# A change to a kernel

A Trainium2 kernel in raw Bass. Each change is traced through the code before it is run; then its result is given, and at the end why.

## The inputs

From the reference program:

~~~python
D_MODEL = 1024
BATCH = 1
SEQ = 1024
DEPTH = 2
NSA_HEADS = 8
NSA_KV_HEADS = 2
NSA_GROUP = NSA_HEADS // NSA_KV_HEADS
NSA_HEAD_DIM = 64
NSA_BRANCHES = 3
CMP_BLOCK = 32
CMP_STRIDE = 16
CMP_HIDDEN = 128
SEL_BLOCK = 64
SEL_TOPN = 8
WINDOW = 512
NSA_Q_BLOCK = 64
FORCE_BONUS = 1000.0
GLA_HEADS = 4
GLA_DK = 64
GLA_DV = 128
GLA_GATE_RANK = 16
GLA_TAU = 16.0
GLA_CHUNK = 64
MLA_HEADS = 16
MLA_NOPE = 64
MLA_ROPE = 32
MLA_V = 64
MLA_Q_LORA = 384
MLA_KV_LORA = 256
ROPE_THETA = 10000.0
ATTN_Q_BLOCK = 128
NORM_EPS = 1e-5
NEG_INF = -1e30
DEEPNORM_ALPHA = (2 * DEPTH) ** 0.25
DEEPNORM_BETA = (8 * DEPTH) ** -0.25
N_EVEN = (DEPTH + 1) // 2
N_ODD = DEPTH // 2
NSA_Q_W = NSA_HEADS * NSA_HEAD_DIM
NSA_KV_W = NSA_BRANCHES * 2 * NSA_KV_HEADS * NSA_HEAD_DIM
NSA_GATE_W = NSA_BRANCHES * NSA_HEADS
GLA_QK_W = GLA_HEADS * GLA_DK
GLA_V_W = GLA_HEADS * GLA_DV
EVEN_SPLITS = (NSA_Q_W, NSA_KV_W, NSA_GATE_W, NSA_Q_W, GLA_QK_W, GLA_QK_W, GLA_V_W, GLA_GATE_RANK, GLA_V_W)
def setup_inputs(seed: int = 0) -> dict:
    key = jax.random.key(seed)
    ks = jax.random.split(key, 19)
    def nrm(k, shape, scale):
        return jax.random.normal(k, shape, jnp.float32) * scale
    E, O = N_EVEN, N_ODD
    return {
        "x": nrm(ks[0], (BATCH, SEQ, D_MODEL), 1.0),
        "e_w_in": nrm(ks[1], (E, D_MODEL, EVEN_IN_W), D_MODEL ** -0.5),
        "e_cmp_pe": nrm(ks[2], (E, 2, CMP_BLOCK, NSA_HEAD_DIM), 0.02),
        "e_cmp_w1": nrm(ks[3], (E, 2, CMP_BLOCK * NSA_HEAD_DIM, CMP_HIDDEN), (CMP_BLOCK * NSA_HEAD_DIM) ** -0.5),
        "e_cmp_w2": nrm(ks[4], (E, 2, CMP_HIDDEN, NSA_HEAD_DIM), CMP_HIDDEN ** -0.5),
        "e_gla_w_gate": nrm(ks[5], (E, GLA_GATE_RANK, GLA_QK_W), GLA_GATE_RANK ** -0.5),
        "e_gla_b_gate": nrm(ks[6], (E, GLA_QK_W), 0.1),
        "e_gla_norm": 1.0 + nrm(ks[7], (E, GLA_DV), 0.02),
        "e_w_out": nrm(ks[8], (E, EVEN_OUT_W, D_MODEL), EVEN_OUT_W ** -0.5 * DEEPNORM_BETA),
        "e_ln_g": 1.0 + nrm(ks[9], (E, D_MODEL), 0.02),
        "e_ln_b": nrm(ks[10], (E, D_MODEL), 0.02),
        "o_w_in": nrm(ks[11], (O, D_MODEL, ODD_IN_W), D_MODEL ** -0.5),
        "o_q_norm": 1.0 + nrm(ks[12], (O, MLA_Q_LORA), 0.02),
        "o_w_uq": nrm(ks[13], (O, MLA_Q_LORA, MLA_HEADS * (MLA_NOPE + MLA_ROPE)), MLA_Q_LORA ** -0.5),
        "o_kv_norm": 1.0 + nrm(ks[14], (O, MLA_KV_LORA), 0.02),
        "o_w_ukv": nrm(ks[15], (O, MLA_KV_LORA, MLA_HEADS * (MLA_NOPE + MLA_V)), MLA_KV_LORA ** -0.5),
        "o_w_out": nrm(ks[16], (O, MLA_Z_W, D_MODEL), MLA_Z_W ** -0.5 * DEEPNORM_BETA),
        "o_ln_g": 1.0 + nrm(ks[17], (O, D_MODEL), 0.02),
        "o_ln_b": nrm(ks[18], (O, D_MODEL), 0.02),
    }
def setup_inputs(seed=0):
    import zlib
    import numpy as np
    out = dict(_drawn_inputs(seed))
    spreads = {}
    factors = {'e_cmp_pe': 8.0,
     'e_gla_w_gate': 3.61,
     'e_gla_b_gate': 8.0,
     'e_gla_norm': 8.0,
     'e_ln_g': 2.85,
     'e_ln_b': 2.861,
     'o_q_norm': 8.0,
     'o_kv_norm': 8.0,
     'o_ln_g': 2.877,
     'o_ln_b': 2.903}
    for name, (base, spread) in spreads.items():
        noise = np.random.default_rng([zlib.crc32(name.encode()), seed]).standard_normal(out[name].shape)
        drawn = base * np.exp(spread * noise) if base else spread * noise
        out[name] = __import__('jax').numpy.asarray(drawn.astype(out[name].dtype))
    for name, factor in factors.items():
        out[name] = (out[name] * factor).astype(out[name].dtype)
    return out
~~~

## The kernel

This version passes the check below. Parts that the changes do not touch are left out, as marked.

~~~python
from contextlib import ExitStack
import numpy as np
import concourse.bass as bass
from concourse import mybir
F32 = mybir.dt.float32
F32R = mybir.dt.float32r
BF16 = mybir.dt.bfloat16
ALU = mybir.AluOpType
ACT = mybir.ActivationFunctionType
AX = mybir.AxisListType
P = 128
SEQ = 1024
DM = 1024
TT = SEQ // P
KT = DM // P
CW = 512
# ... lines 17 to 35 left out
def positive_wait(eng, sem, value):
    if isinstance(value, int) and value <= 0:
        return
    eng.wait_ge(sem, value)
# ... lines 40 to 59 left out
    def sb(self, name, shape, dt=F32):
        return self.ctx.enter_context(self.nc.sbuf_tensor(f"{self.tag}_{name}", shape, dt))
# ... lines 62 to 67 left out
def project(core, tag, w_dram, runs, xh, xl, x_raw_dram=None):
    nc = core.nc
    sp = Space(nc, tag)
# ... lines 71 to 91 left out
        before = None
# ... lines 93 to 120 left out
    with nc.Block(f"{tag}_blk") as block:
# ... lines 122 to 138 left out
                for t in range(TT):
                    sync.wait_ge(silu_ready, 8 * silu_at[c] + t + 1)
                    sync.dma_start(run["silu"](t), so[:, t % 4, :]).then_inc(spilled[t % 4], 16)
            each_chunk(sync, load, spill)
            if silu_at:
                for s in range(4):
                    sync.wait_ge(spilled[s], 16 * (TT // 4) * len(silu_at))
        @block.scalar
        def _(act):
            def hi(run, c, i, ks):
                w = run["width"]
                for k in ks:
                    if with_x(c):
                        act.wait_ge(x_in[k % 2], 16 * (k // 2 + 1))
                        nc.scalar.activation(xh[:, k, :], xraw[:, k % 2, :], ACT.Copy).then_inc(xh_ready, 1)
                    act.wait_ge(raw_in[k % RAW], 16 * (c * (KT // RAW) + k // RAW + 1))
                    wait_split_slot(act, c, k)
                    nc.scalar.activation(wh[:, k % WR, 0:w], raw[:, k % RAW, 0:w], ACT.Copy).then_inc(hi_ready, 1)
            def silus(run, c):
                for t in range(TT):
                    act.wait_ge(acc_ready, 8 * c + t + 1)
                    positive_wait(act, spilled[t % 4], 16 * (2 * silu_at[c] + t // 4))
                    nc.scalar.activation(so[:, t % 4, :], ps[:, t, :], ACT.Silu).then_inc(silu_ready, 1)
            each_chunk(act, hi, silus)
        @block.gpsimd
        def _(pool):
            def lo(run, c, i, ks):
                w = run["width"]
                for k in ks:
                    pool.wait_ge(hi_ready, 8 * c + k + 1)
                    nc.gpsimd.tensor_tensor(wl[:, k % WR, 0:w], raw[:, k % RAW, 0:w],
                                            wh[:, k % WR, 0:w].bitcast(F32), ALU.subtract).then_inc(lo_ready, 1)
            each_chunk(pool, lo)
        @block.tensor
        def _(pe):
            def chunk(run, c, i, ks):
                w = run["width"]
                for k in ks:
                    slot = k % WR
                    pe.wait_ge(lo_ready, 8 * c + k + 1)
                    if with_x(c):
                        pe.wait_ge(xl_ready, k + 1)
                    for t in range(TT):
                        if k == 0:
                            wait_bank(pe, c, t)
                        if run["kind"] == "ch":
                            ct, th = t // 2, t % 2
                            ws = (wh[:, slot, ct * P:(ct + 1) * P], wl[:, slot, ct * P:(ct + 1) * P])
                            xs = (xh[:, k, th * CW:(th + 1) * CW], xl[:, k, th * CW:(th + 1) * CW])
                            last = mm3(pe, ps[:, t, :], ws, xs, k == 0, k == KT - 1)
                        else:
                            xs = (xh[:, k, t * P:(t + 1) * P], xl[:, k, t * P:(t + 1) * P])
                            ws = (wh[:, slot, 0:w], wl[:, slot, 0:w])
                            last = mm3(pe, ps[:, t, 0:w], xs, ws, k == 0, k == KT - 1)
                        if k == KT - 1:
                            last.then_inc(acc_ready, 1)
                    if k < KT - 1:
                        last.then_inc(slice_used, 1)
            each_chunk(pe, chunk)
        @block.vector
        def _(dve):
            def x_lo(run, c, i, ks):
                if with_x(c):
                    for k in ks:
                        dve.wait_ge(xh_ready, k + 1)
                        nc.vector.tensor_tensor(xl[:, k, :], xraw[:, k % 2, :], xh[:, k, :].bitcast(F32),
                                                ALU.subtract).then_inc(xl_ready, 1)
                if "silu" not in run and KT - 1 in ks:
                    for t in range(TT):
                        dve.wait_ge(acc_ready, 8 * c + t + 1)
                        dst, src = run["move"](ps, i, t)
                        nc.vector.tensor_copy(dst, src).then_inc(bank_free, 1)
            each_chunk(dve, x_lo)
    sp.close()
def gla(core, ch, mix, gv, og_dram, gate_dram):
    nc, d = core.nc, core.d
    sp = Space(nc, "gla")
    wg = sp.sb("w_gate", [17, 2 * P])
    ident = sp.sb("ident", [P, P])
    trisuf = sp.sb("tri_suffix", [P, 2 * P])
# ... lines 219 to 227 stand in the diff
    qd = sp.sb("q_d", [P, 2, 2, P])
    kd = sp.sb("k_d", [P, 2, GLA_H, P])
    kk = sp.sb("k_k", [P, 2, 2, P])
    kks = sp.sb("k_k_tok", [P, 2, 2 * P])
    cmask = sp.sb("causal", [P, GLA_H, GC], mybir.dt.int32)
    atm = sp.sb("a_t_masked", [P, 2, GLA_H, GC])
    st = sp.sb("state", [P, 3, 2, 2 * P])
    sq = sp.sb("square", [P, P])
    ss = sp.sb("sum_sq", [P, 2, GLA_H])
    var = sp.sb("var", [P, 2, GLA_H])
    rstd = sp.sb("rstd", [P, 2, GLA_H])
    gz = sp.sb("silu_gz", [P, 2, CW])
    on = sp.sb("o_norm", [P, 2, CW])
    og = sp.sb("o_gated", [P, 2, CW])
    p_ga = sp.ps("ga_pre", [P, CW])
    p_b = sp.ps("cums", [P, 2, 2 * P])
    p_kk = sp.ps("kk_tok", [P, CW])
    p_a = sp.ps("a_t", [P, 2 * GLA_H, GC])[:, 0:GLA_H, :]
    p_o = [sp.ps(f"o{i}", [P, GLA_H, P]) for i in range(2)]
    p_u = [sp.ps(f"upd{i}", [P, 2, 2 * P]) for i in range(2)]
    S = lambda n: core.sem(f"gla_{n}")
    consts_in, gz_in = S("consts_in"), [S("gz_in0"), S("gz_in1")]
# ... lines 250 to 255 stand in the diff
    o_ready, upd_ready, state_ready = S("o_ready"), S("upd_ready"), S("state_ready")
    ss_ready, var_ready, rstd_ready = S("ss_ready"), S("var_ready"), S("rstd_ready")
    on_ready, og_ready = S("on_ready"), S("og_ready")
    og_out = [S("og_out0"), S("og_out1")]
    sq_done = S("sq_done")
    with nc.Block("gla_blk") as block:
        @block.sync
        def _(sync):
            sync.dma_start(wg[:, :], d["gla_wg"]).then_inc(consts_in, 16)
            sync.dma_start(ident[:, :], d["ident"]).then_inc(consts_in, 16)
            sync.dma_start(trisuf[:, :], d["tri_suffix"]).then_inc(consts_in, 16)
            sync.dma_start(gn[:, :], d["gla_norm"]).then_inc(consts_in, 16)
            sync.dma_start(cmask[:, :, :], d["gla_causal"]).then_inc(consts_in, 16)
            for i in range(2):
                sync.dma_start(gz[:, i, :], gate_dram[i, :, CW:2 * CW]).then_inc(gz_in[i], 16)
            for i in range(TT):
                sync.wait_ge(og_ready, i + 1)
                sync.dma_start(og_dram[i, :, :], og[:, i % 2, :]).then_inc(og_out[i % 2], 16)
                if i + 2 < TT:
                    sync.dma_start(gz[:, i % 2, :], gate_dram[i + 2, :, CW:2 * CW]).then_inc(gz_in[i % 2], 16)
            for s in range(2):
                sync.wait_ge(og_out[s], 16 * (TT // 2))
        @block.gpsimd
        def _(pool):
            nc.gpsimd.memset(ga_t[:, :], 1.0).then_inc(ones_ready, 1)
            nc.gpsimd.memset(neg_half[:, :], -0.5).then_inc(half_ready, 1)
            nc.gpsimd.memset(st[:, :, :, :], 0.0).then_inc(st_zero, 1)
            nc.gpsimd.memset(kd[:, :, :, :], 0.0).then_inc(st_zero, 1)
            nc.gpsimd.memset(atm[:, :, :, :], 0.0).then_inc(st_zero, 1)
            def power(i):
                if i == 0:
                    pool.wait_ge(half_ready, 1)
                pool.wait_ge(var_ready, i + 1)
                positive_wait(pool, on_ready, 4 * (i - 1))
                nc.gpsimd.tensor_tensor(rstd[:, i % 2, :], var[:, i % 2, :], neg_half[:, :],
                                        ALU.pow).then_inc(rstd_ready, 1)
            for i in range(TT):
                power(i)
        @block.tensor
        def _(pe):
            pe.wait_ge(consts_in, 80)
            for t in range(TT):
                positive_wait(pe, ga_ready, t - 1)
                pe.transpose((p_ga, p_kk)[t % 2][0:16, 0:P], mix[:, t, C_GA:C_GA + 16],
                             ident[:, :]).then_inc(ga_tr, 1)
# ... lines 301 to 313 stand in the diff
                positive_wait(pe, kks_ready, i)
                for p in range(2):
                    last = pe.transpose(p_kk[:, p * P:(p + 1) * P], kk[:, i % 2, p, :], ident[:, :])
                last.then_inc(kk_tr, 1)
            def scores(i):
                positive_wait(pe, atm_ready, i)
                for hf in range(2):
                    for h in range(GLA_H):
                        c = slice(GC * hf, GC * hf + GC)
                        last = pe.matmul(p_a[c, h, :], kd[:, i % 2, h, c], qd[:, i % 2, h // 2, c],
                                         start=True, stop=True, skip_group_check=True)
                last.then_inc(a_ready, 1)
            def products(i):
                o = p_o[i % 2]
                pe.wait_ge(kks_ready, i + 1)
                for hf in range(2):
                    n = 2 * i + hf
                    c = slice(GC * hf, GC * hf + GC)
                    positive_wait(pe, state_ready, 4 * (n - 1))
                    for p in range(2):
                        last = pe.matmul(p_u[n % 2][:, p, :], kks[c, i % 2, p * P:(p + 1) * P],
                                         gv[c, i, p * 2 * P:(p + 1) * 2 * P], start=True, stop=True)
                    last.then_inc(upd_ready, 1)
                pe.wait_ge(atm_ready, i + 1)
                positive_wait(pe, on_ready, 4 * (i - 1))
                for hf in range(2):
                    n = 2 * i + hf
                    c = slice(GC * hf, GC * hf + GC)
                    for h in range(GLA_H):
                        pe.matmul(o[c, h, :], atm[c, i % 2, h, :], gv[c, i, h * P:(h + 1) * P],
                                  start=h == 0, stop=False, skip_group_check=True)
                    positive_wait(pe, state_ready, 4 * n)
                    for p in range(2):
# ... lines 347 to 357 stand in the diff
                    sums(i + 1)
# ... lines 359 to 372 stand in the diff
                positive_wait(act, state_ready, 8 * (i - 1))
                b = p_b[:, :, 0:P]
                nc.scalar.activation(eb[:, i % 2], b, ACT.Exp).then_inc(exps_ready, 1)
                nc.scalar.activation(enb[:, i % 2], b, ACT.Exp, scale=-1.0).then_inc(exps_ready, 1)
                nc.scalar.activation(es[:, i % 2], p_b[:, :, P:2 * P], ACT.Exp).then_inc(exps_ready, 1)
            def copies(i):
                act.wait_ge(kk_tr, i + 1)
                positive_wait(act, upd_ready, 2 * (i - 1))
                nc.scalar.activation(kks[:, i % 2, :], p_kk[:, 0:2 * P], ACT.Copy).then_inc(kks_ready, 1)
            def squares(i):
                act.wait_ge(o_ready, i + 1)
                positive_wait(act, var_ready, i - 1)
                for h in range(GLA_H):
                    positive_wait(act, sq_done, GLA_H * i + h)
# ... lines 387 to 397 stand in the diff
                squares(i)
        @block.vector
        def _(dve):
            dve.wait_ge(ones_ready, 1)
            for t in range(TT):
# ... lines 403 to 414 stand in the diff
                positive_wait(dve, kk_tr, i - 1)
                tok = slice(i * P, (i + 1) * P)
                nc.vector.tensor_tensor(kk[:, i % 2], ch[:, T_GK:T_GK + 2, tok], es[:, i % 2],
                                        ALU.mult).then_inc(dec_ready, 1)
                for q in range(2):
                    r = slice(64 * q, 64 * q + 64)
                    nc.vector.tensor_tensor(kd[r, i % 2, q:GLA_H:2, :], ch[r, T_GK:T_GK + 2, tok], enb[r, i % 2],
                                            ALU.mult).then_inc(dec_ready, 1)
                nc.vector.scalar_tensor_tensor(out=qd[:, i % 2], in0=ch[:, T_GQ:T_GQ + 2, tok], scalar=64 ** -0.5,
                                               in1=eb[:, i % 2], op0=ALU.mult, op1=ALU.mult).then_inc(dec_ready, 1)
            def causal(i):
                dve.wait_ge(a_ready, i + 1)
                positive_wait(dve, o_ready, i - 1)
                nc.vector.copy_predicated(atm[:, i % 2], cmask[:, :, :], p_a[:, :, :]).then_inc(atm_ready, 1)
            def state(i):
                for hf in range(2):
                    n = 2 * i + hf
                    dve.wait_ge(upd_ready, n + 1)
                    positive_wait(dve, o_ready, i)
                    positive_wait(dve, state_ready, 4 * n)
                    for p in range(2):
                        for q in range(2):
                            r = slice(64 * q, 64 * q + 64)
                            dec = eb[r, i % 2, p, GC * hf + GC - 1:GC * hf + GC]
                            nc.vector.scalar_tensor_tensor(
                                out=st[r, (n + 1) % 3, p, q * P:(q + 1) * P],
                                in0=st[r, n % 3, p, q * P:(q + 1) * P], scalar=dec,
                                in1=p_u[n % 2][r, p, q * P:(q + 1) * P], op0=ALU.mult, op1=ALU.add).then_inc(state_ready, 1)
            def norm(i):
                dve.wait_ge(sq_done, GLA_H * (i + 1))
                positive_wait(dve, rstd_ready, i - 1)
                nc.vector.tensor_scalar(var[:, i % 2, :], ss[:, i % 2, :], 1.0 / P, EPS, ALU.mult, ALU.add).then_inc(var_ready, 1)
                dve.wait_ge(rstd_ready, i + 1)
                positive_wait(dve, og_ready, i - 1)
                for h in range(GLA_H):
                    nc.vector.scalar_tensor_tensor(out=on[:, i % 2, h * P:(h + 1) * P], in0=p_o[i % 2][:, h, :],
                                                   scalar=rstd[:, i % 2, h:h + 1], in1=gn[:, :],
                                                   op0=ALU.mult, op1=ALU.mult).then_inc(on_ready, 1)
                dve.wait_ge(on_ready, 4 * (i + 1))
                dve.wait_ge(gz_in[i % 2], 16 * (i // 2 + 1))
                positive_wait(dve, og_out[i % 2], 16 * (i // 2))
                nc.vector.tensor_tensor(og[:, i % 2, :], on[:, i % 2, :], gz[:, i % 2, :], ALU.mult).then_inc(og_ready, 1)
            dve.wait_ge(st_zero, 3)
            dve.wait_ge(consts_in, 80)
            log_gate(0)
            decayed(0)
            for i in range(TT):
                if i + 1 < TT:
                    log_gate(i + 1)
                causal(i)
                state(i)
                if i + 1 < TT:
                    decayed(i + 1)
                norm(i)
    sp.close()
def over(ap, n):
    return ap.unsqueeze(2).broadcast_to([ap.shape[0], ap.shape[1], n])
def compressed(core, ch, mix, gates, onsa, seln):
    nc, d = core.nc, core.d
    sp = Space(nc, "cmp")
    ident = sp.sb("ident", [P, P])
    w1 = sp.sb("w1", [P, 2, CMP_BLOCK // 2, P])
    kz = sp.sb("kv_two_tokens", [P, 2, 3, SEQ])
    w2 = sp.sb("w2", [P, 2, DH])
    bias = sp.sb("alibi_window", [P, 8, 120])
    ovl = sp.sb("overlap", [P, 2 * NSEL])
    valid = sp.sb("valid", [P, 4, 2, NSEL])
    force = sp.sb("force", [P, 4, 2, NSEL])
    hin = sp.sb("h_in", [P, 4, NCMP])
    hex_ = sp.sb("h_exp", [P, 4, NCMP])
    hs = sp.sb("h_silu", [P, 4, NCMP])
    kc = sp.sb("k_cmp", [P, P])
    vc = sp.sb("v_cmp", [P, P])
    s = sp.sb("scores", [P, 2, 8, NCMP])
    pr = sp.sb("probs", [P, 2, 8, NCMP])
    prn = sp.sb("probs_n", [P, 2, 8, NCMP])
    mx = sp.sb("row_max", [P, 2, 8])
    mf = sp.sb("row_max_floor", [P, 2, 8])
    sm = sp.sb("row_sum", [P, 2, 8])
    sf = sp.sb("row_sum_floor", [P, 2, 8])
# ... lines 495 to 504 left out
    S = lambda n: core.sem(f"cmp_{n}")
# ... lines 506 to 516 left out
    with nc.Block("cmp_blk") as block:
        @block.sync
        def _(sync):
# ... lines 520 to 522 left out
            for dst, name in ((ident, "ident"), (w2, "cmp_w2"), (bias, "cmp_bias"),
# ... lines 524 to 592 left out
        def _(act):
# ... lines 594 to 597 left out
            nc.scalar.activation(gates[:, :, :], mix[:, :, C_GATE:C_GATE + 24], ACT.Exp, scale=-1.0).then_inc(gexp_ready, 1)
            act.wait_ge(hin_ready, 2)
            nc.scalar.activation(hex_[:, :, 0:N_CMP], hin[:, :, 0:N_CMP], ACT.Exp, scale=-1.0).then_inc(hexp_ready, 1)
# ... lines 601 to 605 left out
            for i in range(TT):
                act.wait_ge(sub_ready, i + 1)
                positive_wait(act, pn_ready, i - 1)
                nc.scalar.activation(pr[:, i % 2], s[:, i % 2], ACT.Exp).then_inc(p_ready, 1)
# ... lines 610 to 613 left out
        def _(dve):
# ... lines 615 to 619 left out
            nc.vector.tensor_scalar(gates[:, :, :], gates[:, :, :], 1.0, None, ALU.add).then_inc(gate_step, 1)
            dve.wait_ge(gate_step, 1)
            nc.vector.reciprocal(gates[:, :, :], gates[:, :, :]).then_inc(gate_step, 1)
# ... lines 623 to 642 left out
            def soft(i):
# ... lines 644 to 646 left out
                nc.vector.tensor_tensor(s[:, b], p_h[b][:, :].rearrange("p (a b) -> p a b", a=8),
                                        bias[:, :, 56 - 8 * i:56 - 8 * i + NCMP], ALU.add).then_inc(sb_ready, 1)
# ... lines 649 to 653 left out
                nc.vector.tensor_tensor(s[:, b], s[:, b], over(mf[:, b], NCMP), ALU.subtract).then_inc(sub_ready, 1)
# ... lines 655 to 665 left out
            def result(i):
# ... lines 667 to 669 left out
                nc.vector.tensor_tensor(onsa[:, i, :].rearrange("p (a b) -> p a b", a=8),
                                        p_h[3][:, :].rearrange("p (a b) -> p a b", a=8),
                                        over(gates[:, i, 0:8], DH), ALU.mult).then_inc(o_used, 1)
# ... lines 673 to 744 left out
class Softmax:
    def __init__(self, core, sp, tag, sched):
        self.core, self.nc, self.sched = core, core.nc, sched
# ... lines 748 to 757 left out
        S = lambda n: core.sem(f"{tag}_{n}")
# ... lines 759 to 791 left out
    def exp(self, act, it, s):
# ... lines 793 to 798 left out
        self.nc.scalar.activation(self.p[:, s % 4, 0:w], self.p_s[s % 2][:, 0:w], ACT.Exp,
                                  bias=self.nmx[:, s % 8:s % 8 + 1],
# ... lines 801 to 813 left out
    def lo(self, dve, it, m):
        sc, (s, b0, nb) = self.sched, self.sched.chunks[m]
        dve.wait_ge(self.hi_done, sc.m * it + m + 1)
        self.nc.vector.tensor_tensor(self.ptl[:, m % 4, 0:nb * P], self.p_t[m % 2][:, 0:nb * P],
                                     self.pth[:, m % 4, 0:nb * P].bitcast(F32), ALU.subtract).then_inc(self.lo_done, 1)
# ... lines 819 to 827 left out
def nsa_attention(core, ch, mix, gates, onsa, seln):
    nc, d = core.nc, core.d
    sp = Space(nc, "nsa2")
# ... lines 831 to 846 left out
    for br in range(2):
        for n in range(TT):
            for g, i in ((0, TT - 1 - n), (1, n)):
                lo = 0 if br == 0 else max(0, i - WIN_TILES)
                steps.append(dict(i=i, g=g, br=br, lo=lo, hi=i + 1, q=q[g], k=k[br], bias=bias_of(g, br),
# ... lines 852 to 855 left out
    S = lambda n: core.sem(f"nsa2_{n}")
# ... lines 857 to 867 left out
    with nc.Block("nsa2_blk") as block:
# ... lines 869 to 881 left out
        def _(pool):
# ... lines 883 to 887 left out
            def prepare(j):
                pool.wait_ge(q_hi[0], j + 1)
                nc.gpsimd.tensor_tensor(q[0][1][0:64, :].unsqueeze(1), ch[0:64, bass.ds(j, 1), :],
                                        q[0][0][0:64, :].bitcast(F32).unsqueeze(1), ALU.subtract).then_inc(q_lo[0], 1)
# ... lines 892 to 901 left out
        def _(pe):
# ... lines 903 to 905 left out
            def scores(j, s):
# ... lines 907 to 914 left out
                for c in range(0, w, CW):
# ... lines 916 to 918 left out
                    pe.matmul(out, st["bias"](tok), erow[:, keys], start=True, stop=False)
# ... lines 920 to 962 left out
        def _(dve):
            for br in range(2):
                nc.vector.tensor_scalar(kf[:, br, :], ch[:, T_KS + br, :], DH ** -0.5, None, ALU.mult).then_inc(kf_ready, 1)
            for br in range(2):
                dve.wait_ge(kv_hi, br + 1)
                nc.vector.tensor_tensor(k[br][1][:, :], kf[:, br, :], k[br][0][:, :].bitcast(F32),
                                        ALU.subtract).then_inc(kv_lo, 1)
            def prepare(j):
                dve.wait_ge(q_hi[1], j + 1)
                nc.vector.tensor_tensor(q[1][1][64:P, :].unsqueeze(1), ch[64:P, bass.ds(j, 1), :],
                                        q[1][0][64:P, :].bitcast(F32).unsqueeze(1), ALU.subtract).then_inc(q_lo[1], 1)
            prepare(0)
            dve.wait_ge(kv_hi, 3)
            nc.vector.tensor_tensor(v_parts[:, :, :, 1], v_mix, v_parts[:, :, :, 0].bitcast(F32),
                                    ALU.subtract).then_inc(kv_lo, 1)
            def out_step(j, m, s):
# ... lines 979 to 982 left out
                dve_gate = gates[:, i, bass.ds(2 * j + col, 1)]
# ... lines 984 to 1001 left out
def close_layer(core, tag, o_of, gate_of, extra_of, w_dram, res_dram, gb_dram, xh=None, xl=None, out_of=None):
    nc, d = core.nc, core.d
    sp = Space(nc, tag)
# ... lines 1005 to 1026 left out
    S = lambda n: core.sem(f"{tag}_{n}")
# ... lines 1028 to 1039 left out
    with nc.Block(f"{tag}_blk") as block:
# ... lines 1041 to 1073 left out
        def _(pool):
            nc.gpsimd.memset(nh[:, :], -0.5).then_inc(half_ready, 1)
            for k in range(0, KT, 2):
                pool.wait_ge(w_hi, k + 1)
                nc.gpsimd.tensor_tensor(wl[:, k, :], w_raw[:, k % RAW, :], wh[:, k, :].bitcast(F32),
                                        ALU.subtract).then_inc(w_lo[0], 1)
# ... lines 1080 to 1162 left out
        def _(dve):
# ... lines 1164 to 1167 left out
            def lo_o(i):
                positive_wait(dve, y_ready, i - 1)
                for hf in range(2):
                    dve.wait_ge(hi_done, 2 * i + hf + 1)
                    ks = slice(4 * hf, 4 * hf + 4)
                    nc.vector.tensor_tensor(otl[:, i % 2, ks, :], p_t[hf][:, :].rearrange("p (a b) -> p a b", a=4),
                                            oth[:, i % 2, ks, :].bitcast(F32), ALU.subtract).then_inc(lo_done, 1)
            def lo_x(i):
                for hf in range(2):
                    dve.wait_ge(x_hi, 2 * i + hf + 1)
                    ks, tok = slice(4 * hf, 4 * hf + 4), slice(i * P, (i + 1) * P)
                    nc.vector.tensor_tensor(xl[:, ks, tok], p_x[hf][:, :].rearrange("p (a b) -> p a b", a=4),
                                            xh[:, ks, tok].bitcast(F32), ALU.subtract).then_inc(x_lo, 1)
            def layer_norm(i):
# ... lines 1182 to 1194 left out
                nc.vector.tensor_scalar(z[:, b, :], z[:, b, :], mv[:, 0:1], rstd[:, 0:1], ALU.subtract,
                                        ALU.mult).then_inc(zn_ready, 1)
            def lo_w(k):
                dve.wait_ge(w_hi, k + 1)
                nc.vector.tensor_tensor(wl[:, k, :], w_raw[:, k % RAW, :], wh[:, k, :].bitcast(F32),
                                        ALU.subtract).then_inc(w_lo[1], 1)
# ... lines 1201 to 1220 left out
def latents(core, lat, cqh, cql, ckh, ckl, k_bufs):
    nc, d = core.nc, core.d
    sp = Space(nc, "lat")
# ... lines 1224 to 1238 left out
    S = lambda n: core.sem(f"lat_{n}")
# ... lines 1240 to 1242 left out
    with nc.Block("lat_blk") as block:
# ... lines 1244 to 1291 left out
        def _(dve):
# ... lines 1293 to 1298 left out
            for c in range(2):
                nc.vector.tensor_tensor(kr[:, :, 0, c, :], t1[:, 2 * c], t1[:, 2 * c + 1],
                                        ALU.subtract if c == 0 else ALU.add).then_inc(rope_step, 1)
# ... lines 1302 to 1315 left out
            for n, (half, kb) in enumerate(((1, k_bufs[0]), (0, k_bufs[1]))):
                r = slice(64 * half, 64 * half + 64)
                dve.wait_ge(r_hi, n + 1)
                nc.vector.tensor_tensor(kb[1][r, :], p_r[r, :], kb[0][r, :].bitcast(F32), ALU.subtract).then_inc(r_lo, 1)
            for i in range(TT):
# ... lines 1321 to 1323 left out
                for c, (hi, lo, ps, w, nt) in enumerate(((cqh, cql, p_q, QL, QT), (ckh, ckl, p_k, KVL, KVT))):
                    dve.wait_ge(c_hi, 2 * i + c + 1)
                    nc.vector.tensor_tensor(lo[:, :, tok], ps[i % 2][:, 0:w].rearrange("p (a b) -> p a b", a=nt),
                                            hi[:, :, tok].bitcast(F32), ALU.subtract).then_inc(c_lo, 1)
    sp.close()
def mla_attention(core, cq, ck, kb, o_all):
    nc, d = core.nc, core.d
    sp = Space(nc, "mla")
# ... lines 1332 to 1352 left out
    S = lambda n: core.sem(f"mla_{n}")
# ... lines 1354 to 1361 left out
    with nc.Block("mla_blk") as block:
# ... lines 1363 to 1375 left out
        def _(pool):
            def w_split(n):
                pool.wait_ge(w_hi, n + 1)
                nc.gpsimd.tensor_tensor(wl[:, :], w_raw[:, :], wh[:, :].bitcast(F32), ALU.subtract).then_inc(w_lo, 1)
            def q_split(n):
                for h in range(2):
                    pool.wait_ge(q_hi, 2 * n + h + 1)
                    nc.gpsimd.tensor_tensor(q[h][1][:, :], qf[:, h, :], q[h][0][:, :].bitcast(F32),
                                            ALU.subtract).then_inc(q_lo, 1)
# ... lines 1385 to 1487 left out
        def _(dve):
            dve.wait_ge(consts_in, 64)
            def projected(n, i):
# ... lines 1491 to 1496 left out
                if i == 2:
                    for h in range(2):
                        r = slice(64 * h, 64 * h + 64)
                        dve.wait_ge(kv_hi, 3 * n + h + 1)
                        ins = nc.vector.tensor_tensor(kb[h][1][r, :], ps[r, :], kb[h][0][r, :].bitcast(F32), ALU.subtract)
                else:
                    dve.wait_ge(kv_hi, 3 * n + 3)
                    ins = nc.vector.tensor_tensor(v_parts[:, :, :, 1], ps[:, :].rearrange("p (t h d) -> p t h d", t=TT, h=2),
                                                  v_parts[:, :, :, 0].bitcast(F32), ALU.subtract)
# ... lines 1506 to 1526 left out
def build(nc, dram, out, stop_after=None):
    core = Core(nc, dram)
# ... lines 1529 to 1537 left out
    gates = region[:, TT * CW:TT * (CW + 24)].rearrange("p (t c) -> p t c", t=TT)
# ... lines 1539 to 1565 left out
    compressed(core, ch, mix, gates, onsa, seln)
    nsa_attention(core, ch, mix, gates, onsa, seln)
# ... lines 1568 to 1600 left out
def dump(core, out, tiles, drams=(), tag=""):
# ... lines 1602 to 1716 left out
~~~

## The check

Each version is built for the chip and then run in the instruction-level simulator with its race detector on. The run must end, and the outputs must be finite and agree with the reference within bounds. A version can fail by a data race, a semaphore race, a deadlock, NaN or inf, wrong values, a read of memory that it has not written, or a refusal by the build. The simulator fills memory that was never written with NaN and refuses most reads of bytes that still belong to an earlier tile.

## Change 1, to the kernel above

~~~diff
--- before.py
+++ after.py
@@ -219,9 +219,8 @@
     gn = sp.sb("norm_g", [P, P])
     ga_t = sp.sb("ga_t", [17, SEQ])
     neg_half = sp.sb("neg_half", [P, GLA_H])
-    nabs = sp.sb("exp_neg_abs", [P, 2, 2 * P])
-    lnv = sp.sb("softplus", [P, 2, 2 * P])
-    lg = sp.sb("log_a", [P, 2, 2 * P])
+    nabs = sp.sb("softplus", [P, TT, 2 * P])
+    lg = sp.sb("log_a", [P, TT, 2 * P])
     eb = sp.sb("exp_b", [P, 2, 2, P])
     enb = sp.sb("exp_neg_b", [P, 2, 2, P])
     es = sp.sb("exp_suffix", [P, 2, 2, P])
@@ -250,6 +249,7 @@
     ones_ready, half_ready, st_zero = S("ones_ready"), S("half_ready"), S("state_zero")
     ga_tr, ga_ready, pre_ready = S("ga_transposed"), S("ga_ready"), S("pre_ready")
     nabs_ready, e_ready, ln_ready, lg_ready = S("nabs_ready"), S("e_ready"), S("ln_ready"), S("lg_ready")
+    min_ready = S("min_ready")
     b_ready, exps_ready, dec_ready = S("b_ready"), S("exps_ready"), S("decayed_ready")
     kk_tr, kks_ready = S("kk_transposed"), S("kks_ready")
     a_ready, atm_ready = S("a_ready"), S("atm_ready")
@@ -301,13 +301,14 @@
             def gates(i):
                 if i == 0:
                     pe.wait_ge(ga_ready, TT)
-                positive_wait(pe, lg_ready, i)
-                pe.matmul(p_ga[:, 0:2 * P], ga_t[:, i * P:(i + 1) * P], wg[:, :], start=True, stop=True).then_inc(pre_ready, 1)
+                positive_wait(pe, nabs_ready, i - 1)
+                positive_wait(pe, min_ready, i - 1)
+                pe.matmul((p_ga, p_kk)[i % 2][:, 0:2 * P], ga_t[:, i * P:(i + 1) * P], wg[:, :], start=True, stop=True).then_inc(pre_ready, 1)
             def sums(i):
                 pe.wait_ge(lg_ready, i + 1)
                 positive_wait(pe, exps_ready, 3 * i)
                 for p in range(2):
-                    last = pe.matmul(p_b[:, p, :], lg[:, i % 2, p * P:(p + 1) * P], trisuf[:, :], start=True, stop=True)
+                    last = pe.matmul(p_b[:, p, :], lg[:, i, p * P:(p + 1) * P], trisuf[:, :], start=True, stop=True)
                 last.then_inc(b_ready, 1)
             def turn_kk(i):
                 pe.wait_ge(dec_ready, 4 * i + 4)
@@ -347,11 +348,10 @@
                         last = pe.matmul(o[c, 2 * p:2 * p + 2, :], qd[:, i % 2, p, c], st[:, n % 3, p, :],
                                          start=False, stop=p == 1, skip_group_check=True)
                 last.then_inc(o_ready, 1)
-            gates(0)
+            for i in range(TT):
+                gates(i)
             sums(0)
             for i in range(TT):
-                if i + 1 < TT:
-                    gates(i + 1)
                 turn_kk(i)
                 scores(i)
                 if i + 1 < TT:
@@ -359,14 +359,13 @@
                 products(i)
         @block.scalar
         def _(act):
-            def softplus(i):
+            for i in range(TT):
                 act.wait_ge(pre_ready, i + 1)
-                nc.scalar.activation(nabs[:, i % 2, :], p_ga[:, 0:2 * P], ACT.Abs).then_inc(nabs_ready, 1)
-                act.wait_ge(nabs_ready, i + 1)
-                nc.scalar.activation(nabs[:, i % 2, :], nabs[:, i % 2, :], ACT.Exp, scale=-1.0).then_inc(e_ready, 1)
-                act.wait_ge(e_ready, i + 1)
-                positive_wait(act, lg_ready, i - 1)
-                nc.scalar.activation(lnv[:, i % 2, :], nabs[:, i % 2, :], ACT.Ln, bias=1.0).then_inc(ln_ready, 1)
+                nc.scalar.activation(nabs[:, i, :], (p_ga, p_kk)[i % 2][:, 0:2 * P], ACT.Abs).then_inc(nabs_ready, 1)
+            act.wait_ge(nabs_ready, TT)
+            nc.scalar.activation(nabs[:, :, :], nabs[:, :, :], ACT.Exp, scale=-1.0).then_inc(e_ready, 1)
+            act.wait_ge(e_ready, 1)
+            nc.scalar.activation(nabs[:, :, :], nabs[:, :, :], ACT.Ln, bias=1.0).then_inc(ln_ready, 1)
             def decays(i):
                 act.wait_ge(b_ready, i + 1)
                 positive_wait(act, dec_ready, 4 * (i - 1))
@@ -387,11 +386,8 @@
                     ins = nc.scalar.activation(sq[:, :], p_o[i % 2][:, h, :], ACT.Square,
                                                accum_out=ss[:, i % 2, h:h + 1])
                     ins.then_inc(sq_done, 1)
-            softplus(0)
             decays(0)
             for i in range(TT):
-                if i + 1 < TT:
-                    softplus(i + 1)
                 copies(i)
                 if i + 1 < TT:
                     decays(i + 1)
@@ -403,12 +399,15 @@
                 dve.wait_ge(ga_tr, t + 1)
                 nc.vector.tensor_copy(ga_t[0:16, t * P:(t + 1) * P],
                                       (p_ga, p_kk)[t % 2][0:16, 0:P]).then_inc(ga_ready, 1)
+            for i in range(TT):
+                dve.wait_ge(pre_ready, i + 1)
+                nc.vector.tensor_scalar(lg[:, i, :], (p_ga, p_kk)[i % 2][:, 0:2 * P], 0.0, None,
+                                        ALU.min).then_inc(min_ready, 1)
             def log_gate(i):
-                dve.wait_ge(pre_ready, i + 1)
-                dve.wait_ge(ln_ready, i + 1)
-                positive_wait(dve, b_ready, i - 1)
-                nc.vector.scalar_tensor_tensor(out=lg[:, i % 2, :], in0=p_ga[:, 0:2 * P], scalar=0.0,
-                                               in1=lnv[:, i % 2, :], op0=ALU.min, op1=ALU.subtract).then_inc(lg_ready, 1)
+                if i == 0:
+                    dve.wait_ge(min_ready, TT)
+                    dve.wait_ge(ln_ready, 1)
+                nc.vector.tensor_tensor(lg[:, i, :], lg[:, i, :], nabs[:, i, :], ALU.subtract).then_inc(lg_ready, 1)
             def decayed(i):
                 dve.wait_ge(exps_ready, 3 * i + 3)
                 positive_wait(dve, o_ready, i - 1)
~~~

### Trace

1. Hunks in order.
- Buffers: `nabs` and `lg` grow from `[P, 2, 2 * P]` to `[P, TT, 2 * P]`, `lnv` goes, and the name "softplus" moves to `nabs`.
- Semaphores: `min_ready` is added.
- PE `gates(i)`: alternates `p_ga` and `p_kk`, with waits on `nabs_ready` and `min_ready` in place of `lg_ready`. `sums` reads `lg[:, i]`. All eight `gates` run before `sums(0)`.
- ACT: eight Abs, then one Exp and one Ln over the whole of `nabs`.
- DVE: eight `min` operations from PSUM into `lg`. `log_gate` becomes an in-place subtract in SBUF.

2. Space. `nabs` and `lg` go from 2 KiB to 8 KiB each per partition, and 2 KiB of `lnv` goes, so growth is 10 KiB. The printed gla buffers come to roughly 60 KiB. `compressed` alone prints `kz` at 24 KiB and `w1` at 16 KiB, in a phase that also keeps `ch` and `mix`. The sizes of `ch`, `mix` and `gv` are left out, so no total can be formed. No refusal follows from printed numbers.

3. PSUM bank count: `p_ga`, `p_b`, `p_kk`, `p_a`, two `p_o` and two `p_u` make 8 banks, unchanged. A gate matmul writes 256 fp32 columns, 1 KiB, inside one bank.

4. Does `gates(0)` overwrite a transposed block still being copied? `pe.wait_ge(ga_ready, TT)` waits for all eight DVE copies, so `p_ga` and `p_kk` are both read out and `ga_t` is complete. Its row of ones comes from the memset that DVE waits for with `ones_ready` before those copies.

5. Reuse of the two banks by PE. At i=0 and i=1 both new waits have value ≤ 0 and are skipped, and the banks are fresh. At i=2, `nabs_ready >= 1` and `min_ready >= 1` mean Abs(0) and min(0) have left `p_ga`. At i=5 the values are 4, so item 3 has left `p_kk`. At i=7 they are 6, so item 5 has left it. Every write therefore follows both readers of the same slot.

6. ACT against DVE on the slot that has just been filled. ACT runs:
`act.wait_ge(pre_ready, i + 1)` and then Abs on `(p_ga, p_kk)[i % 2][:, 0:2 * P]`.
DVE runs:
`dve.wait_ge(pre_ready, i + 1)` and then `ALU.min` on the same slice.
Does anything place one after the other? ACT does not wait for `min_ready`, and DVE does not wait for `nabs_ready` in this loop. Both are released by the same increment. At i=0 both read `p_ga`, all 128 partitions, columns 0 to 255. At i=3 both read `p_kk`, and at i=7 `p_kk` again.

7. What was there before the change? DVE waited for `ln_ready` at i + 1, and Ln came after Abs through `nabs_ready` and `e_ready`. That chain kept the two PSUM readers apart, and it went with the hunk. As data, two reads do not conflict. As PSUM accesses they do: the Trainium skill's page "PSUM — Partial Sum Buffer" states that ScalarE and VectorE on one bank and quadrant at once raise `PSUM_COLLISION`, reads against reads included, and that colliding readers mostly get wrong data. Here both cover all four quadrants of one bank. This is an unordered bank conflict.

8. Other PSUM pairs. PE may write `p_kk` for i=1 while the readers are on `p_ga` for i=0, which is a different bank. ACT can be on item 1 while DVE is still on item 0, again in different banks. Only the same-index pair meets.

9. The in-place activations. `act.wait_ge(nabs_ready, TT)` precedes Exp, and `act.wait_ge(e_ready, 1)` precedes Ln. Exp increments once, as the wait asks. All of `nabs[:, 0:8]` is written by the Abs loop before Exp reads 2048 elements per partition.

10. The subtract. `log_gate(0)` waits for `min_ready` at TT and `ln_ready` at 1, so both inputs exist for every slot, and later calls inherit that on the same engine. Arithmetic: min(x,0) − ln(1+exp(−|x|)) is the former formula split in two. Both tensor inputs are in SBUF and start at partition 0; the `min` has one PSUM input and an SBUF fp32 output.

11. Removed waits. `positive_wait(dve, b_ready, i - 1)` protected a two-slot `lg`; each index now has its own slot, written by min(i) and subtract(i) only. The `lg_ready` wait in softplus protected `lnv`, which is gone. `p_b` reuse is still closed by `positive_wait(pe, exps_ready, 3 * i)`.

12. `turn_kk(0)` also writes `p_kk`. It waits for `dec_ready` at 4, and `decayed(0)` on DVE follows `exps_ready`, which needs `sums(0)`, which needs `lg_ready`, which was sent after `min_ready >= 8` and `ln_ready >= 1`. Item 7's two readers are therefore finished.

13. Deadlock. PE at `gates(7)` needs `nabs_ready` and `min_ready` at 6; ACT and DVE need only `pre_ready` at 6 for that. ACT reaches Ln after `pre_ready` 8, DVE then passes `log_gate(0)`, PE passes `sums(0)`, ACT passes `decays(0)`. No cycle forms. Each new semaphore has one incrementing engine.

14. Weighing. Data dependencies, slot reuse and arithmetic hold, and no deadlock appears. What remains is step 6: eight pairs of PSUM reads by ACT and DVE in one bank and all its quadrants, released together, with no wait between them. A checker that counts only pairs with a write would let this through, which keeps a pass possible. The forecast is a PSUM bank conflict, first at i=0 on `p_ga`.

Verdict before the run: it fails with a data race (chance of passing: 38 in 100).

### Result

The version failed with a data race.

~~~text
PsumBankConflict: PSUM bank conflict (core 0): Activation READ(gla_ps_ga_pre) and the earlier DVE READ(gla_ps_ga_pre) both use PSUM bank 0, partitions 0-31, and nothing orders them: the earlier instruction is DVE instruction #57 and engine Activation is only synchronized with DVE instructions through #56.
Prior Instruction I-2672 : DVE TensorScalarPtr wait:S[gla_pre_ready]>=1 out=[dt.float32@gla_log_a_set:[[2048, 128], [1, 256]]] in=[dt.float32@gla_ps_ga_pre_set:[[512, 128], [1, 256]], 0] op0=AluOpType.min reverse0=False op1=AluOpType.bypass reverse1=False apply_transpose=False is_tensor_scalar_addr=False is_scalar_tensor_tensor=False is_tensor_tensor_scan=False negate_second_output=False  update:S[gla_min_ready]++1
Current Instruction I-2490 : ACT Activation wait:S[gla_pre_ready]>=1 out=[dt.float32@gla_softplus_set:[[2048, 128], [1, 256]]] in=[dt.float32@gla_ps_ga_pre_set:[[512, 128], [1, 256]], 0, 1, 0] func=ActivationFunctionType.Abs  update:S[gla_nabs_ready]++1
~~~

## Trying a fix

Step 6 found this fault. The message pairs DVE instruction #57, the `min` on `gla_ps_ga_pre` released by `gla_pre_ready` at 1, with ACT's Abs released by the same count; ACT is synchronized only through #56. Abs(i) needs a wait for `min_ready` at i + 1.

~~~diff
--- before.py
+++ after.py
@@ -362,4 +362,5 @@
             for i in range(TT):
                 act.wait_ge(pre_ready, i + 1)
+                act.wait_ge(min_ready, i + 1)
                 nc.scalar.activation(nabs[:, i, :], (p_ga, p_kk)[i % 2][:, 0:2 * P], ACT.Abs).then_inc(nabs_ready, 1)
             act.wait_ge(nabs_ready, TT)
~~~

Each Abs now follows the `min` of its own index, so all eight pairs are ordered, on `p_ga` and on `p_kk`. The next `min` on a bank follows the gate matmul, which waits for both readers. DVE's `min` loop waits only for `pre_ready`, so no cycle forms, and no space is added. The remaining risk is a second fault later in the phase or in a left-out line; the printed waits show none. Chance of passing: 91 in 100.

The patched version passed the check.

The pass confirms that the wait for `min_ready` at i + 1 cures the fault, and that no second fault was hidden behind it; the patched version was not run on a chip. The patch gives up the overlap of Abs(i) with the `min` of the same index and keeps the rest of the change. Putting `dve.wait_ge(nabs_ready, i + 1)` before the `min` would order the same pair the other way round. Either wait is enough.

## Why change 1 failed

ScalarE and VectorE reads of one bank and quadrant collide, reads against reads included; the check and the PSUM page of the Trainium skill agree on that. Before the change, DVE's read stood behind `dve.wait_ge(ln_ready, i + 1)`, and Ln came after Abs through `nabs_ready` and `e_ready`. The page adds that the run ends with error 1004 and that colliding readers mostly get wrong data. By that page the two reads would collide on trn2 hardware whenever they overlap in time (not run).

The trace in hindsight. The forecast was right. Steps 6 and 7 decided it and hold: step 6 found both engines released by `pre_ready` alone, and step 7 named the lost `ln_ready` chain and the read-against-read rule.

Recounted: 10 KiB growth (two buffers by 6 KiB, less 2 KiB), 8 banks, `kz` 24 KiB and `w1` 16 KiB all hold. Step 2 left the total open because sizes are left out; the patched version keeps the same buffers, and its pass settles space. The same pass supports steps 5 and 9 to 13 in the simulator, with one wait more on ACT, behind a DVE loop that needs only `pre_ready`. Step 14's doubt whether the checker counts two reads is settled: it does.

To carry over. When a PSUM read by ScalarE or VectorE is split, moved or loses a wait, look for accesses of the other engine to the same bank and the same 32-partition quadrant. Each such pair must be ordered, even though both only read. Reads in different banks, or in different quadrants of one bank, need no such order.
